# A change to a kernel

A Trainium2 kernel in raw Bass. Each change is traced through the code before it is run; then its result is given, and at the end why.

## The inputs

From the reference program:

~~~python
D_MODEL = 2048
BATCH = 1
SEQ = 256
DEPTH = 1
DEC_BATCH = 1
DEC_SEQ = 32
PAST_LEN = 256
CHUNK = 64
Q_BLOCK = 128
ROPE_THETA = 500000.0
EPS = 1e-6
A_HEADS = 8
A_KV_HEADS = 2
A_HEAD_DIM = 128
A_ROT = A_HEAD_DIM // 4
A_WIDTH = A_HEADS * A_HEAD_DIM
IDX_HEADS = 16
IDX_DIM = 64
IDX_ROT = IDX_DIM // 4
TOPK_MAX = 256
B_HEADS = 8
Q_LORA = 512
KV_LORA = 512
NOPE_DIM = 128
ROPE_DIM = 64
V_DIM = 128
B_WIDTH = B_HEADS * V_DIM
SPLIT_SIZES = (A_WIDTH, A_KV_HEADS * A_HEAD_DIM, A_KV_HEADS * A_HEAD_DIM, A_WIDTH,
               IDX_HEADS * IDX_DIM, IDX_DIM, IDX_HEADS,
               Q_LORA, KV_LORA, ROPE_DIM, B_WIDTH, 2 * D_MODEL)
PROJ_WIDTH = sum(SPLIT_SIZES)
kernel_name = 'dsa_mla_gated_hybrid_stream_step'
_drawn_inputs = setup_inputs
def setup_inputs(seed: int = 0) -> dict:
    key = jax.random.key(seed)
    ks = jax.random.split(key, 20)
    f32 = jnp.float32
    nrm = lambda k, shape, s: jax.random.normal(k, shape, f32) * s
    return {
        'x_prompt': nrm(ks[0], (BATCH, SEQ, D_MODEL), 1.0),
        'x_sample': nrm(ks[1], (DEC_BATCH, DEC_SEQ, D_MODEL), 1.0),
        'cache_a_k': nrm(ks[2], (DEPTH, DEC_BATCH, PAST_LEN, A_KV_HEADS, A_HEAD_DIM), 1.0),
        'cache_a_v': nrm(ks[3], (DEPTH, DEC_BATCH, PAST_LEN, A_KV_HEADS, A_HEAD_DIM), 1.0),
        'cache_idx_k': nrm(ks[4], (DEPTH, DEC_BATCH, PAST_LEN, IDX_DIM), 1.0),
        'cache_mla_ckv': nrm(ks[5], (DEPTH, DEC_BATCH, PAST_LEN, KV_LORA), 1.0),
        'cache_mla_krope': nrm(ks[6], (DEPTH, DEC_BATCH, PAST_LEN, ROPE_DIM), 1.0),
        'norm_g': 1.0 + nrm(ks[7], (DEPTH, D_MODEL), 0.01),
        'w_in': nrm(ks[8], (DEPTH, D_MODEL, PROJ_WIDTH), D_MODEL ** -0.5),
        'w_uq': nrm(ks[9], (DEPTH, Q_LORA, B_HEADS, NOPE_DIM + ROPE_DIM), Q_LORA ** -0.5),
        'q_norm_g': 1.0 + nrm(ks[10], (DEPTH, Q_LORA), 0.01),
        'kv_norm_g': 1.0 + nrm(ks[11], (DEPTH, KV_LORA), 0.01),
        'w_uk': nrm(ks[12], (DEPTH, KV_LORA, B_HEADS, NOPE_DIM), KV_LORA ** -0.5),
        'w_uv': nrm(ks[13], (DEPTH, KV_LORA, B_HEADS, V_DIM), KV_LORA ** -0.5),
        'w_o_a': nrm(ks[14], (DEPTH, A_WIDTH, D_MODEL), A_WIDTH ** -0.5),
        'w_o_b': nrm(ks[15], (DEPTH, B_WIDTH, D_MODEL), B_WIDTH ** -0.5),
        'w_out': nrm(ks[16], (DEPTH, D_MODEL, D_MODEL), D_MODEL ** -0.5),
        'final_g': 1.0 + nrm(ks[17], (D_MODEL,), 0.01),
    }
def setup_inputs(seed=0):
    import zlib
    import numpy as np
    out = dict(_drawn_inputs(seed))
    spreads = {}
    factors = {'cache_mla_krope': 3.687,
     'norm_g': 5.558,
     'q_norm_g': 8.0,
     'kv_norm_g': 5.511,
     'final_g': 5.651}
    for name, (base, spread) in spreads.items():
        noise = np.random.default_rng([zlib.crc32(name.encode()), seed]).standard_normal(out[name].shape)
        drawn = base * np.exp(spread * noise) if base else spread * noise
        out[name] = __import__('jax').numpy.asarray(drawn.astype(out[name].dtype))
    for name, factor in factors.items():
        out[name] = (out[name] * factor).astype(out[name].dtype)
    return out
~~~

## The kernel

This version passes the check below. Parts that the changes do not touch are left out, as marked.

~~~python
from contextlib import ExitStack
import numpy as np
import concourse.bass as bass
from concourse import mybir
F32 = mybir.dt.float32
F32R = mybir.dt.float32r
ALU = mybir.AluOpType
ACT = mybir.ActivationFunctionType
AX_X = mybir.AxisListType.X
P = 128
D_MODEL = 2048
SEQ, DEC, PAST = 256, 32, 256
NTOK = DEC + SEQ
NKEY = PAST + NTOK
# ... lines 15 to 21 left out
LORA = 512
KD = D_MODEL // P
KL = LORA // P
KH = KD // 2
TOPK_PROMPT = SEQ // 4
TOPK_SAMPLE = (PAST + DEC) // 4
NEG = -1e30
TAKEN = -3e38
A_SCALE = A_DIM ** -0.5
B_SCALE = (NOPE + ROPE) ** -0.5
COL_AQ, COL_AK, COL_AV, COL_AGATE, COL_IQ, COL_IK, COL_IW, COL_CQ, COL_CKV, COL_KR, COL_BGATE, COL_MG, PROJ = (
    0, 1024, 1280, 1536, 2560, 3584, 3648, 3664, 4176, 4688, 4752, 5776, 9872)
TOK = [(0, DEC), (DEC, P), (DEC + P, P)]
# ... lines 35 to 40 stand in the diff
STEP_AK = 2 * G_AK
STEP_CQ = 2 * G_CQ
STEP_FILL_A = 2 * G_FILL_A
STEP_UQ = 2 * G_FILL_B
STEP_UK = STEP_UQ + 4
STEP_UV = STEP_UK + 2
STEP_FILL_B = STEP_UV + 2
LATE = STEP_FILL_B - STEP_UQ
STEP_MG = STEP_FILL_B + 8
STEP_GATE = STEP_MG + 16
STEP_Y = STEP_GATE + 16
STEP_OUT = STEP_Y + 16
# ... lines 53 to 58 stand in the diff
    return slice(1024 * (q % 2), 1024 * (q % 2) + 1024)
def merge_tile(group):
    return {G_FILL_A: 8, G_FILL_B: 0, G_MG: 16}[max(g for g in (G_FILL_A, G_FILL_B, G_MG) if g <= group)] \
        + 2 * (group - max(g for g in (G_FILL_A, G_FILL_B, G_MG) if g <= group))
class Tally:
    def __init__(self, sem):
        self.sem, self.n, self.it, self.per = sem, 0, None, 0
    def add(self, ins):
        ins.then_inc(self.sem, 1)
# ... lines 68 to 76 left out
def attention_units():
    units = []
    for g in range(A_KV):
        units.append(("A", 0, g))
        units += [("A", kind, h) for h in range(GRP * g, GRP * g + GRP) for kind in (1, 2)]
    for g in range(2):
        units.append(("B", 0, g))
        units += [("B", kind, h) for h in range(4 * g, 4 * g + 4) for kind in (1, 2)]
    return units
FILLING = 4 * 4 * KH
def filling(turn, units, filled):
    left = FILLING - filled
    return range(filled + turn * left // (units + 1), filled + (turn + 1) * left // (units + 1)) if turn >= 0 else ()
UNITS = attention_units()
N_A = sum(u[0] == "A" for u in UNITS)
KEYS = [(0, PAST + DEC), (PROMPT, P), (PROMPT, 2 * P)]
KEY_TILES = [[(0, P, 0), (P, P, 1), (2 * P, DEC, 2)], [(0, P, 3)], [(0, P, 3), (P, P, 4)]]
# ... lines 94 to 99 left out
FILLED_A = 14
# ... lines 101 to 110 left out
def hybrid_layer(nc, d):
    def rows(ap, k):
        return ap.rearrange("(k p) n -> p k n", p=P)
    w_in = rows(d["w_in"], KD)
# ... lines 115 to 119 left out
    w_out = rows(d["w_out"], KD)
    ctx = ExitStack()
    with ctx:
        def sem(name):
            return ctx.enter_context(nc.semaphore(name))
        def at(name, shape, offset, dtype=F32):
            t = nc.alloc_sbuf_tensor_at(name, shape, dtype, offset=offset)
            end = offset + 4 * int(np.prod(shape[1:]))
            assert end <= nc.sbuf_usable_end, (name, end)
            return t, end
        def row(start, *parts):
            made = []
            for name, shape, *dtype in parts:
                t, start = at(name, shape, start, *dtype)
# ... lines 134 to 147 stand in the diff
            ("sq_z", [P, KL, NTOK]), ("lat_var", [P, 2, NTOK]), ("lat_r", [P, 2, NTOK]))
        og_lo, _ = at("og_lo", [P, 16, NTOK], o_base, F32R)
        at_x = arena + 8 * NKEY
        at_f = at_x + 32 * NKEY
        at_y = at_f + 32 * NTOK
        at_v = at_y + 32 * NTOK + 32 * NKEY + 16 * NTOK
        kr_t, _ = at("kr_t", [P, 2, NKEY], arena)
        x_t, _ = at("x_t", [P, KD, NTOK], at_y)
# ... lines 156 to 163 stand in the diff
            at_l, ("cq_hi", [P, KL, NTOK], F32R), ("cq_lo", [P, KL, NTOK], F32R), ("ckv_tok", [P, 3, LORA]),
            ("iw_tok", [P, 3, IDX_HEADS]), ("top8", [P, 2, 8]), ("ik_tok", [P, 3, P]), ("kr_tok", [P, 3, ROPE]))
        ckv_past, score, s_end = row(at_y, ("ckv_past", [P, 2, LORA]), ("score", [P, 3, PAST + DEC]))
        relu_ring, _ = at("relu_ring", [P, 4, 512], at_l)
        k_past, idx_past, kr_past, _ = row(
            at_l + 32 * NTOK, ("k_past", [P, 2, 256]), ("idx_past", [P, 2, 2 * IDX_DIM]), ("kr_past", [P, 2, 2 * ROPE]))
        iq_t, _ = at("iq_t", [P, 8, NTOK], at_f)
# ... lines 171 to 177 stand in the diff
        assert v_start == at_v
        qr_t = qr_z
        vb, _ = at("vb", [P, 5, 1024], at_v)
        qr_swap, _ = at("qr_swap", [P, 4, NTOK], at_l + 32 * NTOK)
        merge_g, _ = at("merge_g", [P, 32, NTOK], at_f - 32 * NTOK)
        og_hi, gate_t, gate_x, y_a, y_b, _ = row(
            at_y + 64 * NTOK, ("og_hi", [P, 16, NTOK], F32R), ("gate_t", [P, 2, 2, NTOK]),
            ("gate_x", [P, 2, 2, NTOK]), ("y_a", [P, 2, NTOK]), ("y_b", [P, 2, NTOK]))
        m_hi, m_lo = x_hi, x_lo
        h_tok, _ = at("h_tok", [P, 3, D_MODEL], at_f - 32 * NTOK)
        final_g, h_stage, h_sum, h_sq, h_ss, _ = row(
            at_y + 64 * NTOK, ("final_g_sb", [P, D_MODEL]), ("h_stage", [P, 2, 2, NTOK]),
            ("h_sum", [P, 2, 3, 256]), ("h_sq", [P, 256]), ("h_ss", [P, 3, 8]))
        ps = ctx.enter_context(nc.psum_tensor("ps", [P, 8, 512], F32))
# ... lines 192 to 197 left out
        raw_landed = [sem(f"raw_landed{i}") for i in range(RAW)]
# ... lines 199 to 217 left out
        ones_set, h_cleared, gate_mixed = sem("ones_set"), sem("h_cleared"), sem("gate_mixed")
        scores_ready, scores_read, neg_ready, p_ready, pn_ready = (
            sem(n) for n in ("scores_ready", "scores_read", "neg_ready", "p_ready", "pn_ready"))
        pt_ready, pt_copied, o_ready, o_copied = (sem(n) for n in ("pt_ready", "pt_copied", "o_ready", "o_copied"))
# ... lines 222 to 232 left out
        def landed(step, it=0):
            return 16 * (step // RAW + 1) - (16 if step % RAW < 2 else 0) + 16 * it
        @block.sync
        def _(sp):
            for q in range(4):
                ks = slice(QUARTER * q, QUARTER * q + QUARTER)
                dst = raw[:, q // 2, 1024 * (q % 2):1024 * (q % 2) + 1024].rearrange("p (k n) -> p k n", k=QUARTER)
                sp.dma_start(dst, d["w_small"][:, ks, :]).then_inc(small_landed[q], 16)
                sp.dma_start(x_t[:, ks, :], d["x_t"][:, ks, :]).then_inc(x_landed[q], 16)
            def load(step, src, it=0, part=slice(0, 2048)):
                if step >= RAW:
                    sp.wait_ge(lo_done, 2 * (step - RAW + 1 + RAW * it))
                dst = raw[:, step % RAW, part].rearrange("p (k n) -> p k n", k=src.shape[1])
                sp.dma_start(dst, src).then_inc(raw_landed[step % RAW], 16)
# ... lines 247 to 259 left out
            load_w_in(G_FILL_A, 2, COL_MG + P * merge_tile(G_FILL_A))
            for j in range(4):
                load(STEP_UQ + j, w_uq[:, :, 384 * j:384 * j + 384], part=slice(0, 4 * 384))
# ... lines 263 to 278 left out
            for tt, half, by_act, count in ((1, 0, False, 1), (2, 0, True, 1), (1, 1, False, 2), (2, 1, True, 2),
# ... lines 280 to 286 left out
                dst = d["y_sample"] if tt == 0 else d["y_prompt"][t0 - DEC:t0 - DEC + n, :]
                sp.dma_start(dst[:, cols], h_tok[0:n, tt, cols]).then_inc(y_out, 16)
            sp.wait_ge(y_out, 6 * 16)
        @block.gpsimd
        def _(pool):
            pool.memset(ones[:], 1.0).then_inc(ones_set, 1)
            pool.dma_start(norm_g[:], d["norm_g"]).then_inc(consts_landed, 16)
            pool.wait_ge(x_landed[3], 16)
            pool.dma_start(rope_tab[:], d["rope_tab"].rearrange("c p t -> p c t")).then_inc(rope_landed, 16)
            for b, name in enumerate(("q_norm_g", "kv_norm_g")):
                pool.dma_start(lora_g[:, b, :], d[name]).then_inc(lora_g_landed, 16)
            pool.dma_start(ident[:], d["ident"]).then_inc(past_landed, 16)
# ... lines 299 to 305 left out
            pool.wait_ge(xlo_done, KD)
            for half in range(2):
                pool.memset(kr_t[64 * (1 - half):64 * (1 - half) + 64, half, :], 0.0).then_inc(halves_cleared, 1)
            pool.dma_start(va_past[:], rows(d["cache_a_v"], 2)).then_inc(va_landed, 16)
            pool.dma_start(ckv_past[:], rows(d["cache_mla_ckv"], 2)).then_inc(ckv_past_landed, 16)
            pool.wait_ge(tr_copied, 7)
            for tt, (t0, n) in enumerate(TOK):
                def out(name):
                    return d[name + "_sample"] if tt == 0 else d[name + "_prompt"][t0 - DEC:t0 - DEC + n, :]
                pool.dma_start(out("new_a_k"), kv_tok[0:n, tt, 0:256]).then_inc(kv_out, 16)
                pool.dma_start(out("new_a_v"), kv_tok[0:n, tt, 256:512]).then_inc(kv_out, 16)
# ... lines 317 to 319 left out
            for tt, (t0, n) in enumerate(TOK):
                dst = d["new_ckv_sample"] if tt == 0 else d["new_ckv_prompt"][t0 - DEC:t0 - DEC + n, :]
                pool.dma_start(dst, ckv_tok[0:n, tt, :]).then_inc(ckv_out, 16)
            pool.wait_ge(m_done, 8)
            for tt, (t0, n) in enumerate(TOK):
                src = d["x_sample"] if tt == 0 else d["x_prompt"][t0 - DEC:t0 - DEC + n, :]
                pool.dma_start(h_tok[0:n, tt, :], src).then_inc(res_landed, 16)
# ... lines 327 to 331 left out
        def _(pe):
            def three(out, hi, lo, x_h, x_l, first, last):
                nc.tensor.matmul(out, hi, x_h, start=first, stop=False)
                nc.tensor.matmul(out, hi, x_l, start=False, stop=False)
                return nc.tensor.matmul(out, lo, x_h, start=False, stop=last)
            def weights(step, k):
                cols = 1536 if STEP_UQ <= step < STEP_UK else 2048
                return [w[:, step % 2, 0:cols].rearrange("p (k n) -> p k n", k=k) for w in (w_hi, w_lo)]
# ... lines 340 to 346 left out
            def half_group(step, group, half, x_h, x_l, it=0):
                for p in range(2):
                    pe.wait_ge(lo_done, 2 * (step + RAW * it) + p + 1)
# ... lines 350 to 352 left out
            def fill(first_group, part):
                for i in part:
# ... lines 355 to 362 left out
                    last = tile_part(steps_of(group) + half, group, half, m, [PIECE * p + k], x_hi, x_lo)
                    if i % KH == KH - 1:
                        last.then_inc(step_done, 1)
            def w_in_group(group, it=0):
                if group >= 3:
                    pe.wait_ge(pair_read, group - 1 + 2 * it)
                for half in range(2):
                    half_group(steps_of(group) + half, group, half, x_hi, x_lo, it)
            def w_in_groups(group, turns):
# ... lines 372 to 377 stand in the diff
                    pe.wait_ge(lo_done, k // QUARTER + 1)
                pe.wait_ge(xlo_done, k + 1)
                hi, lo = weights(half, KH)
                for m in range(2):
                    cols = slice(m * P, (m + 1) * P)
                    last = three(small[:, m, :], hi[:, row_tile, cols], lo[:, row_tile, cols], x_hi[:, k, :],
                                 x_lo[:, k, :], k == 0, k == KD - 1)
# ... lines 385 to 391 stand in the diff
                w_in_group(g)
            pe.wait_ge(past_landed, 96)
            for g in range(A_KV):
                for t in range(2):
                    last = nc.tensor.transpose(ps[:, 4, (2 * g + t) * P:(2 * g + t + 1) * P],
                                               k_past[:, t, g * P:(g + 1) * P], ident[:])
            last.then_inc(tr_ready, 1)
            for i, past in enumerate((idx_past, kr_past)):
                for t in range(2):
                    last = nc.tensor.transpose(ps[:, 5, (2 * i + t) * P:(2 * i + t + 1) * P], past[:, t, :], ident[:])
            last.then_inc(tr_ready, 1)
            pe.wait_ge(roped, 2)
            for tt, (t0, n) in enumerate(TOK):
                last = nc.tensor.transpose(ps[0:n, 6, tt * P:(tt + 1) * P], ik_z[:, t0:t0 + n], ident[:])
            last.then_inc(tr_ready, 1)
            for tt, (t0, n) in enumerate(TOK):
                last = nc.tensor.transpose(ps[0:n, 7, tt * ROPE:(tt + 1) * ROPE], kr_t[0:ROPE, 0, NEW + t0:NEW + t0 + n],
                                           ident[0:ROPE, 0:ROPE])
            last.then_inc(tr_ready, 1)
            for i in range(IDX_PIECES):
# ... lines 412 to 415 left out
                for u in units_after(i)[::2]:
# ... lines 417 to 419 left out
                    (t0, n), (k0, nk) = TOK[tt], KEYS[tt]
                    for j, h in enumerate(heads):
                        for odd in range(2):
                            rows64 = slice(64 * odd, 64 * odd + 64)
                            last = nc.tensor.matmul(ps[0:n, 4 + (u + odd) % 4, j * nk:(j + 1) * nk],
                                                    iq_t[rows64, h // 2, t0:t0 + n], ik_t[rows64, k0:k0 + nk],
# ... lines 426 to 428 left out
            def sums_of_squares(b):
                pe.wait_ge(sq_done, b + 1)
                for k in range(KL):
                    last = nc.tensor.matmul(ps[:, 4 + b, 0:NTOK], ones[:], sq_z[:, k, :], start=k == 0, stop=k == KL - 1)
# ... lines 433 to 437 left out
            for tt, (t0, n) in enumerate(TOK):
                for g in range(A_KV):
                    nc.tensor.transpose(ps[0:n, 4 + tt, g * P:(g + 1) * P], ka_t[:, g, NEW + t0:NEW + t0 + n], ident[:])
                    last = nc.tensor.transpose(ps[0:n, 4 + tt, (2 + g) * P:(3 + g) * P],
                                               z_stage[:, 0, g, t0:t0 + n], ident[:])
# ... lines 443 to 447 left out
            for b in range(2):
                for k in range(2):
                    for t in range(2):
                        last = nc.tensor.transpose(ps[:, 6 + b, (2 * k + t) * P:(2 * k + t + 1) * P],
                                                   ckv_past[:, t, (2 * b + k) * P:(2 * b + k + 1) * P], ident[:])
# ... lines 453 to 458 left out
            pe.wait_ge(lat_normed, 2 * KL)
            pe.wait_ge(past_lat_lo, 2)
            for tt, (t0, n) in enumerate(TOK):
                for k in range(KL):
                    last = nc.tensor.transpose(ps[0:n, 4 + tt, k * P:(k + 1) * P], lora_z[:, 1, k, t0:t0 + n], ident[:])
# ... lines 464 to 472 stand in the diff
                        last = nc.tensor.matmul(out, aq_t[:, hh, t0:t0 + n], ka_t[:, hh // GRP, k0:k0 + nk],
                                                start=True, stop=True)
                    else:
                        nc.tensor.matmul(out, qn_t[:, hh, t0:t0 + n], kb_t[:, hh, k0:k0 + nk], start=True, stop=False)
                        last = nc.tensor.matmul(out, qr_t[:, hh // 2, t0:t0 + n], kr_t[:, hh % 2, k0:k0 + nk],
                                                start=False, stop=True)
                last.then_inc(scores_ready, 1)
            def turn_probs(u):
                pe.wait_ge(pn_ready, u + 1)
                if u >= 1:
# ... lines 483 to 489 stand in the diff
                pe.wait_ge(pt_copied, u + 1)
                if u >= 1:
                    pe.wait_ge(o_copied, u)
                tiles = KEY_TILES[kind]
                heads = range(4 * h, 4 * h + 4) if branch == "B" and kind == 0 else [h]
# ... lines 495 to 500 stand in the diff
                        else:
# ... lines 502 to 517 stand in the diff
                fill(group, filling(end - first, end - first, filled))
                values(end - 1)
            fill(G_FILL_A, range(FILLED_A))
            pe.wait_ge(tok_copied, 3)
            pe.wait_ge(roped, roped_by(G_AQ + 3))
            pe.wait_ge(va_landed, 16)
            attention(0, N_A, G_FILL_A, FILLED_A)
            pe.wait_ge(lat_lo, 2)
            pe.wait_ge(pair_read, G_FILL_B - 1)
            for j in range(4):
                step = STEP_UQ + j
                pe.wait_ge(lo_done, 2 * step + 2)
                hi, lo = weights(step, KL)
                for i in range(3):
# ... lines 532 to 536 left out
                    for k in range(KL):
                        cols = slice(i * P, (i + 1) * P)
                        last = three(ps[:, (n + 2) % 4, 0:NTOK], hi[:, k, cols], lo[:, k, cols], cq_hi[:, k, :], cq_lo[:, k, :], k == 0, k == KL - 1)
# ... lines 540 to 542 left out
            for h in range(B_HEADS):
# ... lines 544 to 550 left out
                hi, lo = weights(step, KL)
                cols = slice((h % 4) * P, (h % 4 + 1) * P)
                for k in range(KL):
                    for half in range(2):
                        keys = slice(half * NKEY // 2, (half + 1) * NKEY // 2)
                        last = three(ps[:, 2 - 2 * (h % 2) + half, 0:NKEY // 2], hi[:, k, cols], lo[:, k, cols],
                                     ckv_hi[:, k, keys], ckv_lo[:, k, keys], k == 0, k == KL - 1)
# ... lines 558 to 561 left out
            for n in range(10):
# ... lines 563 to 569 left out
                hi, lo = weights(step, KL)
                keys = slice(V_TILES[w], V_TILES[w] + P)
                for k in range(KL):
                    nc.tensor.matmul(ps[:, (n + 2) % 4, :], ckv_hi[:, k, keys], hi[:, k, :], start=k == 0, stop=False)
                    nc.tensor.matmul(ps[:, (n + 2) % 4, :], ckv_hi[:, k, keys], lo[:, k, :], start=False, stop=False)
                    last = nc.tensor.matmul(ps[:, (n + 2) % 4, :], ckv_lo[:, k, keys], hi[:, k, :],
                                            start=False, stop=k == KL - 1)
# ... lines 577 to 582 left out
            attention(N_A, len(UNITS), G_FILL_B, 0)
            w_in_groups(G_MG, 4)
            w_in_groups(G_GATE, 4)
            def branch_out(step, group, b, it=0):
# ... lines 587 to 591 left out
                for p in range(2):
                    pe.wait_ge(lo_done, 2 * (step + RAW * it) + p + 1)
# ... lines 594 to 636 left out
        def _(act):
            def piece_hi(q, it=0):
                step, cols = q // 2, piece_cols(q)
                act.wait_ge(raw_landed[step % RAW], landed(step, it))
                act.wait_ge(step_done, q - 3 + 2 * RAW * it)
                nc.scalar.copy(w_hi[:, step % 2, cols], raw[:, step % RAW, cols]).then_inc(hi_done, 1)
# ... lines 643 to 645 left out
            def to_stage(group):
# ... lines 647 to 653 left out
                src = small if group == G_SMALL else pair(group)
                nc.scalar.copy(z_slot(group), src).then_inc(pair_read, 1)
            act.wait_ge(ones_set, 1)
            nc.scalar.activation(root[:, 3:4], ones[:, 0:1], ACT.Sqrt)
            act.wait_ge(consts_landed, 16)
            for q in range(4):
                cols = slice(1024 * (q % 2), 1024 * (q % 2) + 1024)
                act.wait_ge(small_landed[q], 16)
                nc.scalar.copy(w_hi[:, q // 2, cols], raw[:, q // 2, cols]).then_inc(hi_done, 1)
                act.wait_ge(x_landed[q], 16)
                for k in range(QUARTER * q, QUARTER * q + QUARTER):
                    nc.scalar.activation(x_hi[:, k, :], x_t[:, k, :], ACT.Copy,
                                         scale=norm_g[:, k:k + 1]).then_inc(xhi_done, 1)
# ... lines 667 to 671 left out
            for g in range(G_IQ, G_AK):
                for p in range(4):
                    piece_hi(4 * g + 4 + p)
                    if g == G_IQ and p == 2:
                        act.wait_ge(xvar_done, 1)
                        nc.scalar.activation(x_root[:], x_var[:], ACT.Sqrt).then_inc(xroot_done, 1)
                        for a, b in ((0, 32), (32, 0)):
                            nc.scalar.copy(kr_swap[a:a + 32, :], z_stage[b:b + 32, 0, 1, :]).then_inc(small_copied, 1)
                to_stage(g)
            act.wait_ge(tr_ready, 1)
            nc.scalar.copy(ka_t[:, :, 0:PAST], ps[:, 4, :].rearrange("p (g t) -> p g t", g=2)).then_inc(tr_copied, 1)
            act.wait_ge(tr_ready, 2)
            nc.scalar.copy(ik_t[:, 0:PAST], ps[:, 5, 0:PAST])
            for half in range(2):
                rows64 = slice(64 * half, 64 * half + 64)
                last = nc.scalar.copy(kr_t[rows64, half, 0:PAST], ps[rows64, 5, PAST:2 * PAST])
            last.then_inc(tr_copied, 1)
            for i, dst in enumerate((ik_tok, kr_tok)):
                act.wait_ge(tr_ready, 3 + i)
                width = dst.shape[2]
                nc.scalar.copy(dst[0:DEC, 0, :], ps[0:DEC, 6 + i, 0:width])
                nc.scalar.copy(dst[:, 1:3, :], ps[:, 6 + i, width:3 * width].rearrange("p (t n) -> p t n", t=2))\
                    .then_inc(tr_copied, 1)
            for i in range(IDX_PIECES):
# ... lines 696 to 698 left out
                for u in units_after(i):
# ... lines 700 to 703 left out
                    n, width = TOK[tt][1], KEYS[tt][1] * len(heads)
                    nc.scalar.activation(relu_ring[0:n, u % 4, 0:width], ps[0:n, 4 + u % 4, 0:width], ACT.Relu,
                                         scale=IDX_DIM ** -0.5).then_inc(relu_done, 1)
            for g in range(G_CQ, G_AQ):
# ... lines 708 to 711 left out
                if g == G_CQ + 1:
                    for tt, (_, n) in enumerate(TOK):
                        act.wait_ge(tr_ready, 5 + tt)
                        nc.scalar.copy(kv_tok[0:n, tt, :], ps[0:n, 4 + tt, :]).then_inc(tr_copied, 1)
                if g == G_CQ + 2:
                    act.wait_ge(idx_added, len(IDX_UNITS))
                    for c in range(2):
                        act.wait_ge(past_lat_ready, c + 1)
                        nc.scalar.copy(ckv_hi[:, 2 * c:2 * c + 2, 0:PAST],
# ... lines 721 to 726 left out
            for g in range(G_AQ, G_FILL_A):
                split_hi(2 * g + 2)
                if g == G_FILL_A - 1:
                    act.wait_ge(lat_normed, 2 * KL)
                    nc.scalar.copy(cq_hi[:], lora_z[:, 0, :, :]).then_inc(lat_hi, 1)
                    nc.scalar.copy(ckv_hi[:, :, NEW:NKEY], lora_z[:, 1, :, :]).then_inc(lat_hi, 1)
                split_hi(2 * g + 3)
                to_stage(g)
                if g == G_AQ:
                    act.wait_ge(lat_var_done, 1)
                    nc.scalar.activation(lat_r[:], lat_var[:], ACT.Sqrt).then_inc(lat_root_done, 1)
                    nc.scalar.activation(root[:, 3:4], ones[:, 0:1], ACT.Exp)
            for tt, (_, n) in enumerate(TOK):
                act.wait_ge(tok_ready, tt + 1)
                nc.scalar.copy(ckv_tok[0:n, tt, :], ps[0:n, 4 + tt, :]).then_inc(tok_copied, 1)
            def exponentials(u):
# ... lines 743 to 755 stand in the diff
                    act.wait_ge(o_ready, u - 1)
                tiles = KEY_TILES[UNITS[u][1]]
# ... lines 758 to 788 stand in the diff
            act.wait_ge(o_ready, N_A)
            for j in range(4):
                for i in range(3):
                    n = 3 * j + i
                    act.wait_ge(uq_ready, n + 1)
                    if i == 2:
                        split_hi(STEP_UQ + 2 + j)
                    if i < 2:
                        nc.scalar.copy(qn_t[:, 2 * j + i, :], ps[:, (n + 2) % 4, 0:NTOK]).then_inc(uq_copied, 1)
                    else:
                        nc.scalar.copy(qr_z[:, j, :], ps[:, (n + 2) % 4, 0:NTOK])
                        for a, b in ((0, 32), (32, 0), (64, 96), (96, 64)):
                            last = nc.scalar.copy(qr_swap[a:a + 32, j, :], ps[b:b + 32, (n + 2) % 4, 0:NTOK])
                        last.then_inc(uq_copied, 1)
            for h in range(B_HEADS):
                act.wait_ge(uk_ready, h + 1)
                nc.scalar.copy(kb_t[:, h, :].rearrange("p (a t) -> p a t", a=2),
# ... lines 806 to 811 left out
            attention(N_A, len(UNITS), G_FILL_B, 0)
# ... lines 813 to 829 left out
            def gated_hi(group, it=0):
                act.wait_ge(gate_used, group - G_GATE + 1 + 2 * it)
                nc.scalar.copy(og_hi[:, bass.ds(it * 4 + 2 * (group - G_GATE), 2), :], gate_x[:, group % 2, :, :])\
# ... lines 833 to 857 left out
            def squares(j):
                if j == 0:
                    act.wait_ge(h_cleared, 1)
                for tt, (_, n) in enumerate(TOK):
# ... lines 862 to 864 left out
                    nc.scalar.activation(h_sq[0:n, :], h_sum[0:n, j % 2, tt, :], ACT.Square,
                                         accum_out=h_ss[0:n, tt, j:j + 1]).then_inc(h_squared, 1)
            for half in range(2):
                split_hi(STEP_OUT + half)
            nc.scalar.activation(root[:, 3:4], ones[:, 0:1], ACT.Sqrt)
# ... lines 870 to 889 left out
        def _(dve):
            own = Tally(dve_self)
            def settled(ins):
                dve.wait_ge(dve_self, own.add(ins))
            def piece_lo(q, it=0):
                step, cols = q // 2, piece_cols(q)
                dve.wait_ge(hi_done, q + 1 + 2 * RAW * it)
                nc.vector.tensor_tensor(w_lo[:, step % 2, cols], raw[:, step % RAW, cols],
                                        w_hi[:, step % 2, cols].bitcast(F32), ALU.subtract).then_inc(lo_done, 1)
# ... lines 899 to 943 left out
            def scaled(dst, src, group, it=0):
                dve.wait_ge(step_done, 2 * (steps_of(group) + 2 + RAW * it))
                if isinstance(it, int) and group in (G_AV, G_FILL_A):
                    dve.wait_ge(pair_read, group)
                nc.vector.tensor_tensor(dst, src, x_rstd[:].broadcast_to([P, 2, NTOK]), ALU.mult).then_inc(pair_read, 1)
            def merge_scaled(group, it=0):
                scaled(merge_g[:, bass.ds(it * 4 + merge_tile(group), 2), :], pair(group), group, it)
            def rotate(group, dst, kind, mask):
# ... lines 952 to 955 left out
                nc.vector.tensor_tensor(z_cos[:], z, table(2 * kind, shape), ALU.mult).then_inc(stage_used, 1)
                settled(nc.vector.tensor_tensor(z_shuf[:], z_shuf[:], table(2 * kind + 1, shape), ALU.mult))
                dve.wait_ge(stage_used, rotated_before(group) + 1)
                nc.vector.tensor_tensor(dst, z_cos[:], z_shuf[:], ALU.add).then_inc(roped, 1)
# ... lines 960 to 991 left out
            for i in range(IDX_PIECES):
# ... lines 993 to 995 left out
                if i == 4:
                    rotate(G_AK, ka_t[:, :, NEW:NKEY], 0, SWAP_16)
                for u in units_after(i):
                    tt, heads = IDX_UNITS[u]
                    dve.wait_ge(relu_done, u + 1)
                    n, nk = TOK[tt][1], KEYS[tt][1]
                    for j, h in enumerate(heads):
                        r, s = relu_ring[0:n, u % 4, j * nk:(j + 1) * nk], score[0:n, tt, 0:nk]
                        w = iw_tok[0:n, tt, h:h + 1]
                        if tt not in begun:
                            ins = nc.vector.tensor_scalar(s, r, w, None, ALU.mult)
                            begun.add(tt)
                        else:
                            ins = nc.vector.scalar_tensor_tensor(out=s, in0=r, scalar=w, in1=s, op0=ALU.mult,
                                                                 op1=ALU.add)
                        if j < len(heads) - 1:
                            settled(ins)
                    ins.then_inc(idx_added, 1)
                    dve.wait_ge(idx_added, u + 1)
            for tt in (1, 2):
                settled(nc.vector.memset(score[0:CHUNK, tt, KEYS[tt][1] - CHUNK:KEYS[tt][1]], TAKEN))
            def take_eight(tt, r):
                n, nk = TOK[tt][1], KEYS[tt][1]
                src = score if r == 0 else work
                settled(nc.vector.max(top8[0:n, 0, :], src[0:n, tt, 0:nk]))
                settled(nc.vector.match_replace(work[0:n, tt, 0:nk], top8[0:n, 0, :], src[0:n, tt, 0:nk], TAKEN))
            def selection(tt):
                n, nk = TOK[tt][1], KEYS[tt][1]
                w = work[0:n, tt, 0:nk]
                settled(nc.vector.tensor_tensor(w, w, score[0:n, tt, 0:nk], ALU.not_equal))
# ... lines 1026 to 1038 left out
            for i in range(2, STEP_FILL_A - STEP_CQ):
                g, half = G_CQ + i // 2, i % 2
                if g < G_FILL_A - 1 or half == 0:
# ... lines 1042 to 1051 left out
                if g >= G_AQ and half == 1:
                    rotate(g, aq_t[:, 2 * (g - G_AQ):2 * (g - G_AQ) + 2, :], 0, SWAP_16)
                if g == G_CQ + 3 and half == 0:
                    for b in range(2):
                        dve.wait_ge(past_lat_hi, b + 1)
                        cols = slice(2 * b, 2 * b + 2)
                        nc.vector.tensor_tensor(ckv_lo[:, cols, 0:PAST], ps[:, 6 + b, :].rearrange("p (k t) -> p k t", k=2),
                                                ckv_hi[:, cols, 0:PAST].bitcast(F32), ALU.subtract).then_inc(past_lat_lo, 1)
# ... lines 1060 to 1064 left out
                if g == G_AQ + 2:
# ... lines 1066 to 1068 left out
                    for k in range(KL):
                        nc.vector.scalar_tensor_tensor(
                            out=lora_z[:, b, k, :], in0=lora_z[:, b, k, :], scalar=lora_g[:, b, k:k + 1],
                            in1=lat_r[:, b, :], op0=ALU.mult, op1=ALU.mult).then_inc(lat_normed, 1)
            dve.wait_ge(lat_normed, 2 * KL)
            split_lo(STEP_FILL_A + 1)
            for q in range(1, 4):
                settled(nc.vector.tensor_copy(work[DEC * q:DEC * q + DEC, 0, :], work[0:DEC, 0, :]))
            def cq_low():
                dve.wait_ge(lat_hi, 1)
                nc.vector.tensor_tensor(cq_lo[:], lora_z[:, 0, :, :], cq_hi[:].bitcast(F32), ALU.subtract)\
                    .then_inc(lat_lo, 1)
            def ckv_low():
                dve.wait_ge(lat_hi, 2)
                nc.vector.tensor_tensor(ckv_lo[:, :, NEW:NKEY], lora_z[:, 1, :, :], ckv_hi[:, :, NEW:NKEY].bitcast(F32),
# ... lines 1084 to 1093 stand in the diff
                else:
                    if kind:
                        settled(nc.vector.memset(ps[0:CHUNK, bank, nk - CHUNK:nk], NEG))
                    settled(nc.vector.tensor_reduce(mx[:, i:i + 1], ps[:, bank, 0:nk], AX_X, ALU.max))
# ... lines 1098 to 1104 stand in the diff
                nc.vector.tensor_scalar(probs[:, i, 0:nk], probs[:, i, 0:nk], inv_p[:, i:i + 1], None,
                                        ALU.mult).then_inc(pn_ready, 1)
            def copy_out(u):
# ... lines 1108 to 1119 stand in the diff
                    if i % KH == KH - 1:
                        piece_lo(2 * steps_of(group) + i // KH + 4)
                    if i % (4 * KH) == 4 * KH - 1:
                        if group == G_FILL_A:
# ... lines 1124 to 1142 stand in the diff
                split_lo(STEP_UQ + j)
            dve.wait_ge(uq_copied, 12)
            shape = [P, 4, NTOK]
            settled(nc.vector.tensor_tensor(qr_z[:], qr_z[:], table(4, shape), ALU.mult))
            settled(nc.vector.tensor_tensor(qr_swap[:], qr_swap[:], table(5, shape), ALU.mult))
            nc.vector.tensor_tensor(qr_t[:], qr_z[:], qr_swap[:], ALU.add).then_inc(q_roped, 1)
# ... lines 1149 to 1158 left out
            attention(N_A, len(UNITS), G_FILL_B, 0, late={0: lambda: split_lo(STEP_FILL_B + 1)})
# ... lines 1160 to 1172 left out
            def gated(group, it=0):
# ... lines 1174 to 1178 left out
                nc.vector.tensor_tensor(x, t, o_t[:, bass.ds(it * 4 + 2 * (group - G_GATE), 2), :], ALU.mult)\
# ... lines 1180 to 1202 left out
            def merge_a(j, it=0):
                dve.wait_ge(step_done, 2 * (STEP_Y + 2 * j + 1 + RAW * it))
# ... lines 1205 to 1207 left out
            def merge_b(j, it=0):
                dve.wait_ge(step_done, 2 * (STEP_Y + 2 * j + 2 + RAW * it))
# ... lines 1210 to 1277 left out
    for kind, (width, rot) in enumerate(((A_DIM, A_DIM // 4), (IDX_DIM, IDX_DIM // 4), (ROPE, ROPE))):
# ... lines 1279 to 1290 left out
    for name, width in (("new_a_k", 256), ("new_a_v", 256), ("new_idx_k", IDX_DIM), ("new_ckv", LORA),
                        ("new_krope", ROPE))]
SHAPES = [(1, SEQ, D_MODEL), (1, DEC, D_MODEL)] + [
    (1, 1, n, *width) for n in (SEQ, DEC)
    for width in ((A_KV, A_DIM), (A_KV, A_DIM), (IDX_DIM,), (LORA,), (ROPE,))]
def kernel(**inputs):
# ... lines 1297 to 1310 left out
    both = np.concatenate([arrays["in_x_sample"], arrays["in_x_prompt"]], axis=0)
    arrays["in_x_t"] = np.ascontiguousarray(both.T.reshape(KD, P, NTOK).transpose(1, 0, 2))
    w = arrays["in_w_in"]
    first = np.concatenate([w[:, COL_IK:COL_IK + P], w[:, COL_KR:COL_KR + P]], axis=1)
# ... lines 1315 to 1324 left out
~~~

## The check

Each version is built for the chip and then run in the instruction-level simulator with its race detector on. The run must end, and the outputs must be finite and agree with the reference within bounds. A version can fail by a data race, a semaphore race, a deadlock, NaN or inf, wrong values, a read of memory that it has not written, or a refusal by the build. The simulator fills memory that was never written with NaN and refuses most reads of bytes that still belong to an earlier tile. The race detector takes semaphore waits and drains, with what follows from them, as order. Queue order serves between TensorE's matmuls and transposes, except in the row-tile case below; on another engine it does not order a compute instruction's write after an earlier compute instruction's read, whatever the distance. It also counts as data races, when nothing orders them, two engines on one PSUM bank and 32-partition quadrant, reads included; two matmuls from different row tiles of one tiling mode into one bank and quadrant; and two Pool instructions in which different Q7 cores both read or both write the same 16 partitions, the cores being counted from each operand's start partition. A wait on an engine's compute instruction covers its earlier compute instructions. Most reads of SBUF or PSUM bytes last written under another tensor's name are refused, padding included.

## Change 1, to the kernel above

~~~diff
--- before.py
+++ after.py
@@ -35,6 +35,7 @@
 NEW = PAST
 PROMPT = PAST + DEC
 QUARTER = KD // 4
+WARM = 24
 DVE_LAST, ACT_LAST = (1, 0), 2
 RAW = 4
 G_SMALL, G_IQ, G_AK, G_AV, G_CQ, G_AQ, G_FILL_A, G_FILL_B, G_MG, G_GATE, G_END = 0, 1, 5, 6, 7, 11, 15, 19, 23, 31, 39
@@ -53,6 +54,9 @@
 def steps_of(group):
     return 2 * group + (LATE if group >= G_FILL_B else 0)
 PIECE = KH // 2
+AHEAD = 2
+SCORE_BANKS = (4, 5, 7)
+TURN_BANK, OUT_AT = 6, 3 * P
 def piece_cols(q):
     if STEP_UQ <= q // 2 < STEP_UK:
         return slice(768 * (q % 2), 768 * (q % 2) + 768)
@@ -134,14 +138,15 @@
                 start = -(-start // 32) * 32
                 made.append(t)
             return (*made, start)
-        (x_hi, x_lo, raw, w_hi, w_lo, ident, ones, rope_tab, norm_g, lora_g, small_t, x_rstd, o_base) = row(
+        (norm_g, x_hi, x_lo, small_t, raw, w_hi, w_lo, ident, ones, rope_tab, lora_g, small_u, x_rstd, o_base) = row(
             -(-nc.sbuf_base // 64) * 64,
-            ("x_hi", [P, KD, NTOK], F32R), ("x_lo", [P, KD, NTOK], F32R), ("raw", [P, RAW, 2048]),
+            ("norm_g_sb", [P, KD]), ("x_hi", [P, KD, NTOK], F32R), ("x_lo", [P, KD, NTOK], F32R), ("small_t", [P, 16]),
+            ("raw", [P, RAW, 2048]),
             ("w_hi", [P, 2, 2048], F32R), ("w_lo", [P, 2, 2048], F32R), ("ident_sb", [P, P]), ("ones", [P, P]),
-            ("rope_sb", [P, 6, NTOK]), ("norm_g_sb", [P, KD]), ("lora_g", [P, 2, KL]), ("small_t", [P, 24]),
+            ("rope_sb", [P, 6, NTOK]), ("lora_g", [P, 2, KL]), ("small_u", [P, 12]),
             ("x_rstd", [P, 1, NTOK]))
         ss, var, root, rstd = (small_t[:, 4 * i:4 * i + 4] for i in range(4))
-        mx, neg_mx, sum_p, inv_p = (small_t[:, 16 + 2 * i:18 + 2 * i] for i in range(4))
+        mx, neg_mx, sum_p, inv_p = (small_u[:, 3 * i:3 * i + 3] for i in range(4))
         o_t, arena = at("o_t", [P, 16, NTOK], o_base)
         z_stage, z_shuf, z_cos, sq_z, lat_var, lat_r, _ = row(
             o_base, ("z_stage", [P, 2, 2, NTOK]), ("z_shuf", [P, 2, NTOK]), ("z_cos", [P, 2, NTOK]),
@@ -156,8 +161,8 @@
         x_sq, x_ss, x_var, x_root, d_end = row(at_x, ("x_sq", [P, KD, NTOK]), ("x_ss", [P, NTOK]), ("x_var", [P, NTOK]),
                                                ("x_root", [P, NTOK]))
         assert d_end <= at_y
-        probs_a, masked, probs_ta, aq_t, ka_t, va_past, kv_tok, work, at_l = row(
-            at_y, ("probs_a", [P, 2, PAST + DEC]), ("masked", [P, 2, PAST + DEC]), ("probs_ta", [P, 2, 3, P]),
+        probs_a, probs_ta, aq_t, ka_t, va_past, kv_tok, work, at_l = row(
+            at_y, ("probs_a", [P, AHEAD + 2, PAST + DEC]), ("probs_ta", [P, 2, 3, P]),
             ("aq_t", [P, 8, NTOK]), ("ka_t", [P, A_KV, NKEY]), ("va_past", [P, 2, 256]), ("kv_tok", [P, 3, 512]),
             ("work", [P, 3, PAST + DEC]))
         cq_hi, cq_lo, ckv_tok, iw_tok, top8, ik_tok, kr_tok, _ = row(
@@ -171,7 +176,7 @@
         lora_z, _ = at("lora_z", [P, 2, KL, NTOK], at_f)
         ik_t, ik_z, kr_swap, _ = row(at_x, ("ik_t", [P, NKEY]), ("ik_z", [P, NTOK]), ("kr_swap", [P, NTOK]))
         ckv_hi, ckv_lo, _ = row(at_x, ("ckv_hi", [P, KL, NKEY], F32R), ("ckv_lo", [P, KL, NKEY], F32R))
-        probs_b, probs_tb, p_end = row(at_x, ("probs_b", [P, 2, PAST + DEC]), ("probs_tb", [P, 2, 3, P]))
+        probs_b, probs_tb, p_end = row(at_x, ("probs_b", [P, AHEAD + 1, PAST + DEC]), ("probs_tb", [P, 2, 3, P]))
         assert p_end <= at_f - 32 * NTOK
         qn_t, kb_t, qr_z, v_start = row(
             at_y, ("qn_t", [P, 8, NTOK]), ("kb_t", [P, B_HEADS, NKEY]), ("qr_z", [P, 4, NTOK]))
@@ -372,6 +377,9 @@
                 with pe.Fori(0, turns) as it:
                     for j in range(2):
                         w_in_group(group + j, it)
+            pe.wait_ge(ones_set, 1)
+            for n in range(WARM):
+                nc.tensor.matmul(ps[:, 7, 0:P], ones[:], ones[:], start=True, stop=True)
             for k in range(KD):
                 half, row_tile = k // KH, k % KH
                 if k % QUARTER == 0:
@@ -385,7 +393,6 @@
                 if k % QUARTER == QUARTER - 1:
                     last.then_inc(step_done, 1)
             w_in_group(G_IQ)
-            pe.wait_ge(ones_set, 1)
             pe.wait_ge(xss_done, 1)
             nc.tensor.matmul(ps[:, 6, 0:NTOK], ones[:], x_ss[:], start=True, stop=True).then_inc(xsum_ready, 1)
             for g in range(G_IQ + 1, G_AK):
@@ -464,9 +471,9 @@
                 last.then_inc(tok_ready, 1)
             def scores(u):
                 branch, kind, h = UNITS[u]
-                (t0, n), (k0, nk), bank = TOK[kind], KEYS[kind], 4 + u % 2
-                if u >= 2:
-                    pe.wait_ge(scores_read if UNITS[u - 2][0] == "A" else p_ready, u - 1)
+                (t0, n), (k0, nk), bank = TOK[kind], KEYS[kind], SCORE_BANKS[u % 3]
+                if u >= 3:
+                    pe.wait_ge(scores_read if UNITS[u - 3][0] == "A" else p_ready, u - 2)
                 for i, hh in enumerate(range(4 * h, 4 * h + 4) if kind == 0 else [h]):
                     out = ps[n * i:n * i + n, bank, 0:nk]
                     if branch == "A":
@@ -483,7 +490,8 @@
                     pe.wait_ge(pt_copied, u)
                 probs = (probs_a, probs_b)[u >= N_A]
                 for j, (off, nk, _) in enumerate(KEY_TILES[UNITS[u][1]]):
-                    last = nc.tensor.transpose(ps[0:nk, 6, j * P:(j + 1) * P], probs[:, u % 2, off:off + nk], ident[:])
+                    last = nc.tensor.transpose(ps[0:nk, TURN_BANK, j * P:(j + 1) * P], probs[:, u % 3, off:off + nk],
+                                               ident[:])
                 last.then_inc(pt_ready, 1)
             def values(u):
                 branch, kind, h = UNITS[u]
@@ -495,6 +503,7 @@
                 width = P // len(heads)
                 probs_t = (probs_ta, probs_tb)[u >= N_A]
                 for i, hh in enumerate(heads):
+                    out = ps[:, TURN_BANK, OUT_AT + width * i:OUT_AT + width * (i + 1)]
                     for j, (_, nk, t) in enumerate(tiles):
                         if branch == "B":
                             v = vb[0:nk, t, hh * P:(hh + 1) * P]
@@ -502,16 +511,16 @@
                             g = h if kind == 0 else h // GRP
                             v = va_past[:, t, g * P:(g + 1) * P] if t < 2 else \
                                 kv_tok[0:nk, t - 2, (2 + g) * P:(3 + g) * P]
-                        last = nc.tensor.matmul(ps[:, 7, width * i:width * (i + 1)], v,
-                                                probs_t[0:nk, u % 2, j, width * i:width * (i + 1)],
+                        last = nc.tensor.matmul(out, v, probs_t[0:nk, u % 2, j, width * i:width * (i + 1)],
                                                 start=j == 0, stop=j == len(tiles) - 1)
                 last.then_inc(o_ready, 1)
             def attention(first, end, group, filled):
-                scores(first)
+                for u in range(first, first + AHEAD):
+                    scores(u)
                 for u in range(first, end):
                     fill(group, filling(u - first, end - first, filled))
-                    if u + 1 < end:
-                        scores(u + 1)
+                    if u + AHEAD < end:
+                        scores(u + AHEAD)
                     turn_probs(u)
                     if u > first:
                         values(u - 1)
@@ -743,13 +752,14 @@
                 branch, kind, _ = UNITS[u]
                 nk = KEYS[kind][1]
                 act.wait_ge(neg_ready, u + 1)
-                if u >= 2:
-                    act.wait_ge(pt_ready, u - 1)
-                probs = (probs_a, probs_b)[u >= N_A]
-                src = masked[:, u % 2, 0:nk] if branch == "A" else ps[:, 4 + u % 2, 0:nk]
-                nc.scalar.activation(probs[:, u % 2, 0:nk], src, ACT.Exp, bias=neg_mx[:, u % 2:u % 2 + 1],
+                if branch == "A":
+                    dst = src = probs_a[:, u % 3, 0:nk]
+                else:
+                    act.wait_ge(pt_ready, u - 2)
+                    dst, src = probs_b[:, u % 3, 0:nk], ps[:, SCORE_BANKS[u % 3], 0:nk]
+                nc.scalar.activation(dst, src, ACT.Exp, bias=neg_mx[:, u % 3:u % 3 + 1],
                                      scale=A_SCALE if branch == "A" else B_SCALE,
-                                     accum_out=sum_p[:, u % 2:u % 2 + 1]).then_inc(p_ready, 1)
+                                     accum_out=sum_p[:, u % 3:u % 3 + 1]).then_inc(p_ready, 1)
             def copy_turned(u):
                 act.wait_ge(pt_ready, u + 1)
                 if u >= 2:
@@ -758,31 +768,39 @@
                 probs_t = (probs_ta, probs_tb)[u >= N_A]
                 full = sum(nk == P for _, nk, _ in tiles)
                 last = nc.scalar.copy(probs_t[:, u % 2, 0:full, :],
-                                      ps[:, 6, 0:full * P].rearrange("p (j q) -> p j q", j=full))
+                                      ps[:, TURN_BANK, 0:full * P].rearrange("p (j q) -> p j q", j=full))
                 if full < len(tiles):
                     nk = tiles[full][1]
-                    last = nc.scalar.copy(probs_t[0:nk, u % 2, full, :], ps[0:nk, 6, full * P:(full + 1) * P])
+                    last = nc.scalar.copy(probs_t[0:nk, u % 2, full, :], ps[0:nk, TURN_BANK, full * P:(full + 1) * P])
                 last.then_inc(pt_copied, 1)
             def merge_tanh(group, it=0):
                 act.wait_ge(pair_read, group + 1 + 2 * it)
                 tiles = merge_g[:, bass.ds(it * 4 + merge_tile(group), 2), :]
                 nc.scalar.activation(tiles, tiles, ACT.Tanh, scale=0.5).then_inc(merge_done, 1)
-            def after(group, part):
+            def next_hi(group, part):
                 for i in part:
                     if i % KH == KH - 1:
                         piece_hi(2 * steps_of(group) + i // KH + 4)
+            def tanh_of(group, part):
+                for i in part:
                     if i % (4 * KH) == 4 * KH - 1:
                         merge_tanh(group + i // (4 * KH))
             def attention(first, end, group, filled):
-                exponentials(first)
+                def part(turn):
+                    return filling(turn, end - first, filled)
+                for u in range(first, first + AHEAD):
+                    exponentials(u)
                 for u in range(first, end):
                     copy_turned(u)
-                    if u + 1 < end:
-                        exponentials(u + 1)
-                    after(group, filling(u - first - 1, end - first, filled))
+                    if u + AHEAD < end:
+                        exponentials(u + AHEAD)
+                    next_hi(group, part(u - first - 1))
+                    tanh_of(group, part(u - first - 3))
                 for turn in range(end - first - 1, end - first + 1):
-                    after(group, filling(turn, end - first, filled))
-            after(G_FILL_A, range(FILLED_A))
+                    next_hi(group, part(turn))
+                for turn in range(end - first - 3, end - first + 1):
+                    tanh_of(group, part(turn))
+            next_hi(G_FILL_A, range(FILLED_A))
             attention(0, N_A, G_FILL_A, FILLED_A)
             act.wait_ge(kv_out, 12 * 16)
             act.wait_ge(ckv_out, 48)
@@ -1084,10 +1102,12 @@
                                         ALU.subtract).then_inc(lat_lo, 1)
             def row_max(u):
                 branch, kind, _ = UNITS[u]
-                nk, bank, i = KEYS[kind][1], 4 + u % 2, u % 2
+                nk, bank, i = KEYS[kind][1], SCORE_BANKS[u % 3], u % 3
                 dve.wait_ge(scores_ready, u + 1)
                 if branch == "A":
-                    nc.vector.tensor_tensor_reduce(out=masked[:, i, 0:nk], in0=ps[:, bank, 0:nk], in1=work[:, kind, 0:nk],
+                    if u >= 3:
+                        dve.wait_ge(pt_ready, u - 2)
+                    nc.vector.tensor_tensor_reduce(out=probs_a[:, i, 0:nk], in0=ps[:, bank, 0:nk], in1=work[:, kind, 0:nk],
                                                    scale=1.0, scalar=TAKEN, op0=ALU.add, op1=ALU.max,
                                                    accum_out=mx[:, i:i + 1]).then_inc(scores_read, 1)
                     dve.wait_ge(scores_read, u + 1)
@@ -1098,7 +1118,7 @@
                 nc.vector.tensor_scalar(neg_mx[:, i:i + 1], mx[:, i:i + 1], -(A_SCALE if branch == "A" else B_SCALE),
                                         None, ALU.mult).then_inc(neg_ready, 1)
             def normalise(u):
-                nk, i = KEYS[UNITS[u][1]][1], u % 2
+                nk, i = KEYS[UNITS[u][1]][1], u % 3
                 probs = (probs_a, probs_b)[u >= N_A]
                 dve.wait_ge(p_ready, u + 1)
                 settled(nc.vector.reciprocal(inv_p[:, i:i + 1], sum_p[:, i:i + 1]))
@@ -1108,12 +1128,13 @@
                 branch, kind, h = UNITS[u]
                 t0, n = TOK[kind]
                 base = 0 if branch == "A" else 8
+                out = ps[:, TURN_BANK, OUT_AT:OUT_AT + P]
                 dve.wait_ge(o_ready, u + 1)
                 if kind == 0:
                     ins = nc.vector.tensor_copy(o_t[:, base + 4 * h:base + 4 * h + 4, 0:DEC],
-                                                ps[:, 7, 0:P].rearrange("p (h t) -> p h t", h=4))
+                                                out.rearrange("p (h t) -> p h t", h=4))
                 else:
-                    ins = nc.vector.tensor_copy(o_t[:, base + h, t0:t0 + n], ps[:, 7, 0:P])
+                    ins = nc.vector.tensor_copy(o_t[:, base + h, t0:t0 + n], out)
                 ins.then_inc(o_copied, 1)
             def after(group, part):
                 for i in part:
@@ -1124,19 +1145,23 @@
                             dve.wait_ge(lat_lo, 2)
                         merge_scaled(group + i // (4 * KH))
             def attention(first, end, group, filled, late):
-                row_max(first)
+                for u in range(first, first + AHEAD):
+                    row_max(u)
+                normalise(first)
                 for u in range(first, end):
-                    normalise(u)
                     if u + 1 < end:
-                        row_max(u + 1)
-                    after(group, filling(u - first - 1, end - first, filled))
+                        normalise(u + 1)
+                    if u + AHEAD < end:
+                        row_max(u + AHEAD)
+                    if u > first:
+                        copy_out(u - 1)
+                    after(group, filling(u - first - 2, end - first, filled))
                     if u - first in late:
                         late[u - first]()
-                    if u > first:
-                        copy_out(u - 1)
-                after(group, filling(end - first - 1, end - first, filled))
-                copy_out(end - 1)
-                after(group, filling(end - first, end - first, filled))
+                for turn in range(end - first - 2, end - first + 1):
+                    if turn == end - first:
+                        copy_out(end - 1)
+                    after(group, filling(turn, end - first, filled))
             after(G_FILL_A, range(FILLED_A))
             attention(0, N_A, G_FILL_A, FILLED_A, late={0: cq_low, 2: ckv_low})
             for j in range(2, 6):
~~~

### Trace

1. The hunks, in order.
- Constants: `WARM = 24`, `AHEAD = 2`, `SCORE_BANKS = (4, 5, 7)`, `TURN_BANK, OUT_AT = 6, 3 * P`.
- SBUF row: `norm_g` moves first, `small_t` shrinks to 16 columns, and `small_u` (12 columns) holds `mx, neg_mx, sum_p, inv_p`, three slots each.
- `masked` disappears; `probs_a` has 4 slots, `probs_b` 3.
- PE: 24 matmuls into bank 7, with the `ones_set` wait moved ahead of them.
- PE attention: scores rotate over banks 4, 5, 7 and run two units ahead; transposes stay in bank 6; outputs move from bank 7 to bank 6, columns 384 to 511.
- ACT: exponentials of branch A run in place in `probs_a`; `after` is split into `next_hi` and `tanh_of`.
- DVE: `row_max` writes `probs_a` after a `pt_ready` wait; `normalise` runs one unit ahead, `row_max` two; `copy_out` reads bank 6.

2. Space. `probs_a` is now 4*288*4 = 4608 bytes, equal to the old `probs_a` plus `masked`, so `at_l` stays relative to `at_y`. `probs_b` plus `probs_tb` take 3456 + 3072 = 6528 bytes from `at_x`. The assert allows 32*544 - 32*288 = 8192 bytes. The small tensors change by tens of bytes. This closes.

3. Warm matmuls. Does anything write `ones` late, or use bank 7 meanwhile? `pool.memset(ones[:], 1.0).then_inc(ones_set, 1)` is answered by `pe.wait_ge(ones_set, 1)` before the loop. The printed readers of bank 7 wait on later PE increments, for instance `act.wait_ge(tr_ready, 3 + i)`; the Trainium skill states that matmuls complete in program order, so these follow the warm writes. The result is never read. The later `x_ss` matmul is still behind the same wait.

4. Score banks. Units number 18 for A (two groups of 1 + 8) and 18 for B. Can `scores(3)` overwrite bank 4 too early? It waits for `scores_read` 1, which is `row_max(0)`'s PSUM read. At the branch boundary `scores(18)` waits for `scores_read` 16, so unit 15 has been read; `scores(21)` waits for `p_ready` 19, so unit 18's exponential has finished reading bank 4. For `scores(2)`, bank 7 earlier held the `ckv_past` transposes; `pe.wait_ge(past_lat_lo, 2)` follows DVE's two reads, each of which follows `past_lat_hi`. The rotation closes.

5. Probability slots. `row_max(3)` overwrites slot 0 only after `pt_ready` 1, which is the transpose of unit 0. That transpose waited for `pn_ready` 1, itself after unit 0's normalisation, so `neg_mx`, `sum_p` and `inv_p` of slot 0 are free as well. In branch B the exponential of unit u waits for `pt_ready` u - 2; the score chain holds `row_max(u)` behind the exponential of u - 3. Names agree: DVE writes `probs_a`, ACT rewrites it, DVE normalises it, PE reads it.

6. Could the deeper pipeline deadlock? At u = 0 PE issues `scores(0)`, `scores(1)`, `scores(2)`, then waits for `pn_ready` 1. DVE reaches `normalise(0)` after `row_max(0)` and `row_max(1)`, and ACT has issued exponentials 0 and 1. At u = 1 DVE's `row_max(3)` needs `pt_ready` 1 and `scores(3)`; PE issues `scores(3)` after `turn_probs(0)`. At the last trip the `if u + AHEAD < end` guards skip the extras. No cycle appears in the printed waits. Parts of `fill` are left out, so its waits cannot be traced in full.

7. Bank 6 now holds both transposes and outputs. Is `values(u-1)` ordered against `copy_turned(u)`? PE's trip u runs `turn_probs(u)`, then `values(u - 1)`. Take u = 1.
- `turn_probs(1)` waits for `pn_ready` 2 and `pt_copied` 1, writes bank 6 from column 0, and raises `pt_ready` to 2.
- `values(0)` waits `pe.wait_ge(pt_copied, u + 1)`, that is 1, already met. Its `o_copied` wait is skipped. It writes bank 6, columns 384 to 511, partitions 0 to 127.
- ACT's `copy_turned(1)` waits `act.wait_ge(pt_ready, u + 1)`, that is 2, then reads bank 6, columns 0 to 127, partitions 0 to 127.
`o_ready` is only awaited from u = 2. Both accesses are released by `turn_probs(1)` and neither awaits the other.

8. Does a later trip close it? At u = 5 `copy_turned(5)` waits for `pt_ready` 6 and `o_ready` 4, which covers `values(3)`. PE's `values(4)` waits for `pt_copied` 5 and `o_copied` 4. `copy_turned(5)` would make `pt_copied` 6, which `values(4)` does not need; `values(4)` would make `o_ready` 5, which `copy_turned(5)` does not need. The pair is unordered again. Disjoint columns do not help: the Trainium skill's PSUM page states that two engines on one bank and quadrant collide even at disjoint columns, with no arbitration. Before the change outputs went to bank 7, so this pair was in different banks.

9. DVE in the same bank. `copy_out(u-1)` waits for `o_ready` u and reads bank 6. In DVE's trip u, `normalise(u + 1)` comes before `copy_out(u - 1)`, so `pn_ready` reaches u + 2 first. PE's `turn_probs(u + 1)` needs `pn_ready` u + 2 and `pt_copied` u + 1, not `o_copied` u, so it may write bank 6 while DVE reads it. At u = 1: `turn_probs(2)` needs `pn_ready` 3 and `pt_copied` 2, while `copy_out(0)` only needs `o_ready` 1. `copy_out(0)` against ACT's `copy_turned(1)` is a read against a read in the same bank, also without a wait between them.

10. `tanh_of` lags DVE's `after` by one unit: DVE handles the part of u - 2, ACT that of u - 3. `FILLED_A` is 14, below 32, so the initial part needs no tanh. `merge_tanh` keeps its `pair_read` wait, so this split closes.

11. Weighing. Buffers, slots and score banks close. Steps 7 to 9 leave PE, ACT and DVE sharing bank 6 with missing waits from the second attention unit on, in every trip. The missing order does not depend on timing, so a detector working from waits should report a PSUM bank race at the first attention units. The forecast is a data race.

Verdict before the run: it fails with a data race (chance of passing: 4 in 100).

### Result

The version failed with a data race.

~~~text
PsumBankConflict: PSUM bank conflict (core 0): Activation READ(ps) and the earlier PE WRITE(ps) both use PSUM bank 6, partitions 0-31, and nothing orders them: the earlier instruction is PE instruction #1658 and engine Activation is only synchronized with PE instructions through #1656.
Prior Instruction I-2460 :  PE Matmult out=[dt.float32@ps_set+3456:[[4096, 128], [1, 128]]] in=[dt.float32@probs_ta_77_set+128:[[768, 128], [1, 128]], dt.float32@va_past_80_set+256:[[512, 128], [1, 128]]] start_tensor_calc=False stop_tensor_calc=False tile_size=(128, 128) tile_position=(0, 0) 
Current Instruction I-5894 : ACT TensorCopy wait:S[pt_ready]>=2 out=[dt.float32@probs_ta_77_set+384:[[768, 128], [1, 128]]] in=[dt.float32@ps_set+3072:[[4096, 128], [1, 128]]]  update:S[pt_copied]++1
~~~

## Trying a fix

Step 7 found it: ACT's `copy_turned(1)`, released by `pt_ready` 2, reads bank 6 at 3072; PE #1658, a `values(0)` matmul, writes it at 3456. ACT knows PE only through #1656. Steps 8 and 9 name the repeated pair and the unordered DVE reads, also mended.

~~~diff
--- before.py
+++ after.py
@@ -522,6 +522,9 @@
                     if u + AHEAD < end:
                         scores(u + AHEAD)
+                    if u >= 2:
+                        pe.wait_ge(o_copied, u - 1)
                     turn_probs(u)
                     if u > first:
+                        pe.wait_ge(pt_copied, u + 1)
                         values(u - 1)
                 fill(group, filling(end - first, end - first, filled))
~~~

Bank 6 becomes a chain: `turn_probs(u)`, `copy_turned(u)`, `values(u - 1)`, `copy_out(u - 1)`, `turn_probs(u + 1)`. At unit 18, `pn_ready` 19 already covers `copy_out(17)`, and the last `values` keeps its own waits. The main new risk is a deadlock, but ACT needs only `pt_ready` u + 1 and `o_ready` u - 1, and DVE reaches `copy_out(u - 2)` before unit u's transpose. Left-out lines or a hidden second fault remain; the three score banks and `AHEAD` stay. Chance of passing: 86 in 100.

The patched version passed the check.

The run confirms that the two waits close the reported conflict and that the three-bank pipeline ends; the patched version was not run on a chip. The patch cures the fault. It gives up overlap: `values(u - 1)` now waits for `copy_turned(u)`, and `turn_probs(u)` for `copy_out(u - 2)`. The second wait was not tested alone. Moving the outputs to a bank of their own would also serve, at the cost of a score bank.

## Why change 1 failed

The deciding rule, in the check's text and the Trainium skill's PSUM page alike, is that two engines on one bank and quadrant conflict unless something orders them, reads included and whatever the columns. Before the change the products had bank 7, where `o_ready` and `o_copied` alternated PE and DVE, and bank 6 had `pt_ready` and `pt_copied` between PE and ACT; the waits that joined the two chains were there for `probs_t`, and no wait had to join them for the banks.

A chip would be harmed whenever the accesses overlap: by the skill page it does not arbitrate, raises `PSUM_COLLISION`, and readers mostly get wrong data (not run).

The trace in hindsight. The forecast was right, by the right cause. Step 7 decided it, with the very pair and trip that the message names.

Step 11's "in every trip" is false: trip u = 18 is exempt. `values(17)` stands before `turn_probs(18)` on PE, so `pt_ready` 19 covers it, and `copy_out(17)` stands before `normalise(18)` on DVE, so `pn_ready` 19 covers that. Step 9's order on DVE likewise does not hold at u = 17 and u = 35, where `if u + 1 < end` skips `normalise(u + 1)`; `turn_probs(18)` is therefore ordered after `copy_out(16)`.

Step 9's second fault, DVE reading bank 6 beside PE and ACT, follows from the code but was not reported; the patched version orders those pairs too. Step 6 left `fill`'s unseen waits open; the patched version keeps the two-ahead order with three score banks and ends, even with two more waits on PE.

To carry over. When a change packs a second product into free columns of a PSUM bank, list every engine that touches that bank and check that waits, direct or through other engines, order each two accesses by different engines to one quadrant; the waits that sufficed with separate banks need not order them.
